# A change to a kernel

A Trainium2 kernel in Tile. Each change is traced through the code before it is run; then its result is given, and at the end why.

## The inputs

From the reference program:

~~~python
D_MODEL = 2048
BATCH = 1
SEQ = 256
DEPTH = 2
GRID_W = 64
CTX_LEN = 256
N_MIXERS = 3
EXPAND = 2
D_BRANCH = EXPAND * D_MODEL
FNET_GROUPS = 16
FNET_GROUP_DIM = D_BRANCH // FNET_GROUPS
ATTN_HEAD_DIM = 64
ATTN_Q_HEADS = D_BRANCH // ATTN_HEAD_DIM
ATTN_KV_HEADS = 8
ATTN_GROUP = ATTN_Q_HEADS // ATTN_KV_HEADS
WINDOW = 128
ATTN_BLOCK = 128
ROPE_BASE = 10000.0
GMLP_CHUNK = 128
GMLP_GROUPS = 16
GMLP_GROUP_DIM = D_BRANCH // GMLP_GROUPS
EPS = 1e-6
NEG_INF = -1e30
kernel_name = 'hybrid_fnet_swa_gmlp_prefix_dit'
_drawn_inputs = setup_inputs
def setup_inputs(seed: int = 0) -> dict:
    key = jax.random.key(seed)
    ks = jax.random.split(key, 18)
    n_of = [len(range(m, DEPTH, N_MIXERS)) for m in range(N_MIXERS)]
    kvw2 = 2 * ATTN_KV_HEADS * ATTN_HEAD_DIM
    def nrm(k, shape, s):
        return jax.random.normal(k, shape, jnp.float32) * s
    return {
        'x': nrm(ks[0], (BATCH, SEQ, D_MODEL), 1.0),
        'c': nrm(ks[1], (BATCH, D_MODEL), 1.0),
        'ctx': nrm(ks[2], (BATCH, CTX_LEN, D_MODEL), 1.0),
        'c_ctx': nrm(ks[3], (D_MODEL,), 1.0),
        'norm_g': 1.0 + nrm(ks[4], (DEPTH, D_MODEL), 0.02),
        'ada_w': nrm(ks[5], (DEPTH, D_MODEL, 3 * D_MODEL), 0.5 * D_MODEL ** -0.5),
        'ada_b': nrm(ks[6], (DEPTH, 3 * D_MODEL), 0.02),
        'w_out': nrm(ks[7], (DEPTH, D_BRANCH, D_MODEL), D_BRANCH ** -0.5),
        'fnet_w_in': nrm(ks[8], (n_of[0], D_MODEL, 2 * D_BRANCH), D_MODEL ** -0.5),
        'fnet_w_mix': nrm(ks[9], (n_of[0], FNET_GROUPS, FNET_GROUP_DIM, FNET_GROUP_DIM), FNET_GROUP_DIM ** -0.5),
        'attn_w_in': nrm(ks[10], (n_of[1], D_MODEL, 2 * D_BRANCH + kvw2), D_MODEL ** -0.5),
        'attn_sink': nrm(ks[11], (n_of[1], ATTN_Q_HEADS), 0.5),
        'gmlp_w_in': nrm(ks[12], (n_of[2], D_MODEL, 3 * D_BRANCH), D_MODEL ** -0.5),
        'gmlp_w_s': nrm(ks[13], (n_of[2], GMLP_GROUPS, GMLP_CHUNK, GMLP_CHUNK), GMLP_CHUNK ** -0.5),
        'gmlp_b_s': 1.0 + nrm(ks[14], (n_of[2], GMLP_GROUPS, GMLP_CHUNK), 0.02),
        'gmlp_ln_g': 1.0 + nrm(ks[15], (n_of[2], D_BRANCH), 0.02),
        'gmlp_ln_b': nrm(ks[16], (n_of[2], D_BRANCH), 0.02),
        'final_g': 1.0 + nrm(ks[17], (D_MODEL,), 0.02),
    }
def setup_inputs(seed=0):
    import zlib
    import numpy as np
    out = dict(_drawn_inputs(seed))
    spreads = {}
    factors = {'ctx': 4.084, 'norm_g': 8.0, 'ada_b': 4.499, 'attn_sink': 8.0, 'final_g': 2.823}
    for name, (base, spread) in spreads.items():
        noise = np.random.default_rng([zlib.crc32(name.encode()), seed]).standard_normal(out[name].shape)
        drawn = base * np.exp(spread * noise) if base else spread * noise
        out[name] = __import__('jax').numpy.asarray(drawn.astype(out[name].dtype))
    for name, factor in factors.items():
        out[name] = (out[name] * factor).astype(out[name].dtype)
    return out
~~~

## The kernel

This version passes the check below. Parts that the changes do not touch are left out, as marked.

~~~python
from contextlib import ExitStack, nullcontext
import numpy as np
import concourse.bass as bass
import concourse.tile as tile
from concourse import mybir
from concourse._compat import with_exitstack
from concourse.masks import make_identity
F32 = mybir.dt.float32
F32R = mybir.dt.float32r
AF = mybir.ActivationFunctionType
ALU = mybir.AluOpType
AX = mybir.AxisListType
P = 128
D = 2048
KT = D // P
DB = 4096
NB = DB // P
N = 256
G = 16
GD = 256
NE = 6
EPS = 1e-6
@with_exitstack
def tile_dit(ctx: ExitStack, tc: tile.TileContext, a: dict, out: bass.AP):
    nc = tc.nc
    V, S, PE, GP = nc.vector, nc.scalar, nc.tensor, nc.gpsimd
    const = ctx.enter_context(tc.tile_pool(name="const", bufs=1))
    rawp = ctx.enter_context(tc.tile_pool(name="raw", bufs=3))
    wsp = ctx.enter_context(tc.tile_pool(name="ws", bufs=6))
    actp = ctx.enter_context(tc.tile_pool(name="act", bufs=20))
    pp = ctx.enter_context(tc.tile_pool(name="ps", bufs=8, space=bass.MemoryType.PSUM))
    dram = ctx.enter_context(tc.tile_pool(name="dram", bufs=1, space=bass.MemoryType.DRAM))
    def psum():
        return pp.tile([P, 512], F32, tag="ps", name="ps")
    def raw(src, q=None):
        t = rawp.tile([P, D], F32, tag="raw", name="raw")
        n = src.shape[-1]
        last_dma[0] = (q or nc.sync).dma_start(t[:, :n], src).ins
        return t
    last_dma = [None]
    def act(dt=F32):
        return actp.tile([P, 512], dt, tag="act", name="act")
    def cload(name, shape, q=None, pool=const):
        t = pool.tile(shape, F32, tag=name, name=name)
        (q or nc.gpsimd).dma_start(t, a[name])
        return t
    def split(h, l, src):
        S.copy(h, src)
        V.tensor_tensor(l, src, h.bitcast(F32), op=ALU.subtract)
    def ws(name, dt=F32):
        return wsp.tile([P, 1024], dt, tag="ws", name=name)
    def half_split(t, i):
        h, l = ws("wh", F32R), ws("wl", F32R)
        cast[0] = S.copy(h, t[:, i * 1024 : (i + 1) * 1024]).ins
        V.tensor_tensor(l, t[:, i * 1024 : (i + 1) * 1024], h.bitcast(F32), op=ALU.subtract)
        return h, l
    cast = [None]
    def ws_split(t):
        return [half_split(t, i) for i in range(2)]
    def mm3(o, wh, wl, xh, xl, start, stop):
        PE.matmul(o, wh, xh, start=start, stop=False)
        PE.matmul(o, wh, xl, start=False, stop=False)
        return PE.matmul(o, wl, xh, start=False, stop=stop).ins
    epsd = const.tile([P, 1], F32, name="epsd")
    GP.memset(epsd, EPS)
    def root(r, v, t, src, bias=None, between=lambda: None):
        first = S.activation(t, src, AF.Sqrt, bias=epsd if bias is None else bias, scale=1.0 / D).ins
        vi = V.tensor_scalar(v, src, 1.0 / D, EPS if bias is None else bias, op0=ALU.mult, op1=ALU.add).ins
        with tc.issue_after(vi):
            between()
        V.reciprocal(r, t)
        V.tensor_tensor(t, r, r, op=ALU.mult)
        V.scalar_tensor_tensor(t, t, -0.5, v, op0=ALU.mult, op1=ALU.mult)
        return first, V.scalar_tensor_tensor(r, t, 1.5, r, op0=ALU.add, op1=ALU.mult).ins
    ident = const.tile([P, P], F32, name="ident")
    make_identity(nc, ident)
    ones = const.tile([P, 1], F32, name="ones")
    GP.memset(ones, 1.0)
    mhalf = const.tile([P, 4], F32, name="mhalf")
    GP.memset(mhalf, -0.5)
    def bcast_rows(r4, dst):
        o = psum()
        for t in range(4):
            PE.matmul(o[:, t * P : (t + 1) * P], r4[:, t : t + 1].broadcast_to([P, P]), ident, start=True, stop=True)
        S.copy(dst, o)
    gs0 = const.tile([P, KT, 2], F32, name="gs0")
    sh0 = const.tile([P, KT, 2], F32, name="sh0")
    gt0 = const.tile([P, KT, 2], F32, name="gt0")
    gs1 = const.tile([P, KT, 2], F32, name="gs1")
    sh1 = const.tile([P, KT, 2], F32, name="sh1")
    gt1 = const.tile([P, KT, 1], F32, name="gt1")
# ... lines 92 to 95 left out
    root_set = const.tile([P, 1], F32, name="root_set")
    S.activation(root_set, epsd, AF.Sqrt)
    sel = const.tile([P, 2], F32, name="sel")
    V.tensor_reduce(sel, ident.rearrange("p (c s) -> p s c", s=32)[:, 0:2, :], axis=AX.X, op=ALU.add)
    def load_uh(g, kh, ld=raw):
        v = ld(a["wu"][g, kh])[:, : 8 * 2 * 127].rearrange("p (k s c) -> p k s c", k=8, s=2)
        m = wsp.tile([P, 8, 127], F32, tag="ws", name="wm")
        V.tensor_tensor(m, v[:, :, 0, :], v[:, :, 1, :], op=ALU.subtract)
        V.tensor_tensor(v[:, :, 0, :], v[:, :, 0, :], v[:, :, 1, :], op=ALU.add)
        return v[:, :, 0, :], m
    def wf(name, dt=F32):
        return wfp.tile([P, 1024], dt, tag="wf", name=name)
    def split_uh(v, m, nms=("m", "p")):
        fl = {}
        for nm, t in [(nm, {"m": m, "p": v}[nm]) for nm in nms]:
            l, h = (wf(f"w{nm}{x}", F32R)[:, : 8 * 127].rearrange("p (k c) -> p k c", k=8) for x in "lh")
            split(h, l, t)
            fl[nm] = (h, l)
        return fl
    def raw_u(src):
        ucnt[0] += 1
        if ucnt[0] % 4:
            return raw(src)
        t = rawu.tile([P, D], F32, tag="rawu", name="rawu")
        nc.sync.dma_start(t[:, : src.shape[-1]], src)
        return t
    ucnt = [0]
    def load_u(g):
        return [split_uh(*f) for f in [load_uh(g, kh, raw_u) for kh in range(2)]]
    lay0 = ctx.enter_context(ExitStack())
    adap = lay0.enter_context(tc.tile_pool(name="ada", bufs=1))
    hxp = lay0.enter_context(tc.tile_pool(name="hx", bufs=14))
    c32 = adap.tile([P, KT, 32], F32, name="c32")
# ... lines 129 to 131 left out
    def hxt(dt=F32):
        return hxp.tile([P, 512], dt, tag="hx", name="hx")
    def h_tile(k):
        return hxt(F32R) if k in outer else act(F32R)
    r_bc = adap.tile([P, 512], F32, name="r_bc")
# ... lines 137 to 140 left out
    sx = sta.enter_context(tc.tile_pool(name="sx", reuse_waits="tile", bufs=1))
    zd = [dram.tile([P, 512], F32, name=f"zd{b}") for b in range(NE)]
    wu0 = []
    with tc.tile_pool(name="st", reuse_waits="tile", bufs=1, side="right") as st, ExitStack() as sts:
        dm = sx.tile([P, 2, N], F32, name="dm")
        ss = st.tile([P, 4, 4], F32, name="ss")
        rr = st.tile([P, 4], F32, name="rr")
        f0 = st.tile([P, KT, 2], F32, name="f0")
        sh16 = st.tile([P, KT, 2], F32, name="sh16")
# ... lines 150 to 152 left out
        def raw_st(src):
            n = ring[0] % ring[1]
            ring[0] += 1
            if n < 3:
                t = rawp.tile([P, D], F32, tag="raw", name="raw")
            elif n < 5:
                t = st.tile([P, D], F32, tag="raw2", name="raw2", bufs=2)
            else:
                t = r3[0].tile([P, D], F32, tag="raw3", name="raw3")
            load(t[:, : src.shape[-1]], src)
            return t
        def load(dst, src):
            with tc.issue_after(last_dma[0]) if last_dma[0] else nullcontext():
                last_dma[0] = nc.sync.dma_start(dst, src).ins
        extp = []
        def ext(dt=F32):
            return extp[0].tile([P, 512], dt, tag="ext", name="ext")
# ... lines 170 to 174 left out
        def ada_load(n):
            i, which, kg = strips[n]
            adat[n] = raw_st(a["awp"][which, i, kg])
        for t in range(4):
            xn.append(sx.tile([P, D], F32, tag="xn", name="xn", bufs=4))
# ... lines 180 to 186 left out
        def pinned():
            return tc.issue_after(pe_end[0]) if pe_end[0] else nullcontext()
        def square(t, n=2, b=0):
            w = 2048 // n
            for c, f in enumerate((S, V)):
                dump = wsp.tile([P, 1024], F32, tag="ws", name="dump")[:, 0:w]
                x = xn[t][:, (b + c) * w : (b + c + 1) * w]
                o = ss[:, t, b + c : b + c + 1]
                if f is S:
                    S.activation(dump, x, AF.Square, accum_out=o)
                else:
                    V.tensor_tensor_reduce(dump, x, x, 1.0, 0.0, ALU.mult, ALU.add, o)
        def norm(s, between=lambda: None, under=lambda: None):
            q = slice(2 * s, 2 * s + 2)
            s2 = st.tile([P, 2], F32, name=f"s2{s}")
            with tc.issue_after(rend[0]) if s else nullcontext():
                V.tensor_reduce(s2, ss[:, q, 0 : 2 if s else 4], axis=AX.X, op=ALU.add)
            v, r, t = (st.tile([P, 2], F32, name=f"r{n}{s}") for n in "vrt")
            chain = root(r, v, t, s2, None, between)[1]
            dh = sx.tile([P, 2, N], F32R, name=f"dh{s}")
            dl = sx.tile([P, 2, N], F32R, name=f"dl{s}")
# ... lines 208 to 217 left out
        def xsplit(t, c):
            h, l = (sx.tile([P, 512], F32R, tag=f"xs{j}", name=f"xs{j}", bufs=4) for j in range(2))
            split(h, l, xn[t][:, c * 512 : (c + 1) * 512])
            xs[t, c] = (h, l)
        def dft(s, c):
            xv = [xs.pop((2 * s + tt, c)) for tt in range(2)]
            dh, dl = dd[s]
            for kp in (2 * c, 2 * c + 1):
                o = psum()
                for kk in range(2):
                    for tt in range(2):
                        q = slice((kp % 2) * N + kk * P, (kp % 2) * N + (kk + 1) * P)
                        pe_end[0] = mm3(o[:, kk * N : (kk + 1) * N], xv[tt][0][:, q], xv[tt][1][:, q], dh[:, tt, :], dl[:, tt, :], tt == 0, tt == 1)
                rawx[kp][s] = act()
                S.copy(rawx[kp][s], o)
        xT = [[None, None] for _ in range(8)]
        def turn_x(s, kps):
            o = {kp: psum() for kp in kps}
            for tt in range(2):
                for kp in kps:
                    for kk in range(2):
                        pe_end[0] = PE.transpose(o[kp][:, kk * N + tt * P : kk * N + (tt + 1) * P], xn[2 * s + tt][:, (2 * kp + kk) * P : (2 * kp + kk + 1) * P], ident).ins
            return o
        def copy_x(s, kp, o):
            xT[kp][s] = hxt() if kp < 4 else act()
            if kp % 2:
                S.copy(xT[kp][s], o)
            else:
                V.tensor_copy(xT[kp][s], o)
        def x_load(kp):
            t = xT[kp][1] = hxt()
            load(t.rearrange("p (k n) -> p k n", k=2), a["xT"][:, 2 * kp : 2 * kp + 2, N : 2 * N])
# ... lines 250 to 264 left out
        def rows_of(which):
            r = st.tile([P, 512], F32, tag="rows", name="rows")
            S.copy(r, oa.pop(which))
            return r
        def turn():
# ... lines 270 to 276 left out
            mod = st.tile([P, 4, 2], F32, tag="mod", name="mod")
# ... lines 278 to 284 left out
        def z_load(i):
            if i:
                t = [wf("wr"), wf("wr"), (ws if i == 2 else wf)("wr")]
            else:
                t = [sx.tile([P, D], F32, tag="xn", name="xn", bufs=4) for _ in range(2)]
                t = [t[0][:, 0:1024], t[0][:, 1024:2048], t[1][:, 0:1024]]
            for j in range(2):
                load(t[j], a["wz0"][i, :, j * 1024 : (j + 1) * 1024])
            load(t[2].rearrange("p (b c) -> p b c", b=NE - 4), a["wz"][0 : NE - 4, :, i * 512 : (i + 1) * 512].rearrange("b p c -> p b c"))
            return t
        def z_split(i, t):
            h, l = ((wf if i % 2 else ws)(n, F32R) for n in ("wh", "wl"))
            split(h, l, t)
            return h, l
        def z_w(i, t, half):
            p = z_split(i, t[half])
            if half == 0:
                q = z_split(i, t[2])
                zb[i] = [tuple(x[:, b * 512 : (b + 1) * 512] for x in q) for b in range(NE - 4)]
            for j in (2 * half, 2 * half + 1):
                zw[4 * i + j] = [
                    *(tuple(t[:, (j % 2) * 512 + b * P : (j % 2) * 512 + (b + 1) * P] for t in p) for b in range(4)),
                    *(tuple(t[:, j * P : (j + 1) * P] for t in q) for q in zb[i]),
                ]
# ... lines 309 to 311 left out
        def z_x(k):
            h, l = (ext(F32R), ext(F32R)) if k else (hxt(F32R), hxt(F32R))
            for s in range(2):
                q = slice(s * N, (s + 1) * N)
                t = xT[k // 2][s][:, (k % 2) * N : (k % 2 + 1) * N]
                V.scalar_tensor_tensor(t, t, gs0[:, k, s : s + 1], r_bc[:, q], op0=ALU.mult, op1=ALU.mult)
                S.activation(h[:, q], t, AF.Identity, bias=sh0[:, k, s : s + 1])
                z_l[k] = V.scalar_tensor_tensor(l[:, q], t, sh0[:, k, s : s + 1], h[:, q].bitcast(F32), op0=ALU.add, op1=ALU.subtract).ins
            zx[k] = (h, l)
        def z_step(k, bs=range(NE)):
            if not zo:
                zo.extend(psum() for _ in range(NE))
            with pinned():
                for b in bs:
                    pe_end[0] = mm3(zo[b], *zw[k][b], *zx[k], k == 0, k == KT - 1)
            if NE - 1 in bs:
                zx.pop(k)
# ... lines 329 to 408 left out
        wfp = us.enter_context(tc.tile_pool(name="wfp", reuse_waits="tile", bufs=8))
        extp.append(sts.enter_context(tc.tile_pool(name="extp", reuse_waits="tile", bufs=10, side="right")))
        r3.append(sts.enter_context(tc.tile_pool(name="raw3", reuse_waits="tile", bufs=1, side="right")))
        ub = us.enter_context(tc.tile_pool(name="ub", reuse_waits="tile", bufs=1))
        ch = ub.tile([P, 4, P], F32R, name="ch")
        cl = ub.tile([P, 4, P], F32R, name="cl")
        ring[:] = 0, 6
        for i in range(4):
            for j in range(4):
# ... lines 418 to 436 left out
                if i == 2 and j == 2:
                    cst = wsp.tile([P, 4, P], F32, tag="ws", name="cst")
# ... lines 439 to 450 left out
    uc = us.enter_context(tc.tile_pool(name="uc", reuse_waits="tile", bufs=2, side="right"))
    mk = cload("mk", [96, G], pool=adap)
    wsr = wsp.tile([P, 512], F32, tag="ws", name="wsr")
# ... lines 454 to 459 left out
    ua = us.enter_context(tc.tile_pool(name="ua", reuse_waits="tile", bufs=2))
    def load_m(g):
        m = uc.tile([P, 2, GD], F32, tag="m", name="m", bufs=1) if g else wsp.tile([P, 2, GD], F32, tag="ws", name="m")
        (nc.scalar if g else nc.gpsimd).dma_start(m, a["wm"][g])
        mt = wsp.tile([P, 2, GD], F32, tag="ws", name="mt")
        lr = uc.tile([P, 2, GD], F32R, tag="ml", name="ml")
        mh = uc.tile([P, 2, GD], F32R, tag="mh", name="mh")
# ... lines 467 to 477 left out
        pqh = ua.tile([P, 512], F32R, tag="pqh", name="pqh")
        pql = ua.tile([P, 512], F32R, tag="pql", name="pql")
        split(pqh, pql, o)
        sp = ua.tile([96, GD], F32R, tag="sp", name="sp")
# ... lines 482 to 485 left out
    fd = [dram.tile([P, 512], F32, name=f"fd{b}") for b in range(NB)]
    rawu = us.enter_context(tc.tile_pool(name="rawu", reuse_waits="tile", bufs=1))
    up = us.enter_context(tc.tile_pool(name="up", reuse_waits="tile", bufs=2))
    asp = up.tile([96, 2, 130], F32R, name="asp", bufs=1)
    for g in range(G):
        w = load_u(g) if g else wu0
        if g == 0:
            am = []
            for i in range(2):
                mh = up.tile([P, 2, P], F32R, name=f"mh{i}", bufs=1)
                ml = up.tile([P, 2, P], F32R, name=f"ml{i}", bufs=1)
# ... lines 497 to 503 left out
        def part(xs, ks=range(KT)):
            for nm, c0, c1 in xs:
                if nm not in oa:
                    oa[nm] = psum()[0:127, 0 : 2 * (c1 - c0)].rearrange("p (s j) -> p s j", s=2)
            for k in ks:
                for nm, c0, c1 in xs:
                    wh, wl = w[k // 8][nm]
                    h, l = hx[k]
                    mm3(oa[nm], wh[:, k % 8, :], wl[:, k % 8, :], h[:, :, c0:c1], l[:, :, c0:c1], k == 0, k == KT - 1)
# ... lines 513 to 517 left out
        if g == 0:
# ... lines 519 to 522 left out
            osl = up.tile([32, 2, 130], F32, name="osl", bufs=1)
            S.copy(osl, o2[32:64])
            osp = up.tile([32, 2, 130], F32, name="osp", bufs=1)
# ... lines 526 to 537 left out
        ph = up.tile([127, 2, 130], F32R, tag="aph", name="aph")
        pl = up.tile([127, 2, 130], F32R, tag="apl", name="apl")
        split(ph, pl, oa["p"])
        def mix(g=g, mh=mh, ml=ml, ph=ph, pl=pl, pqh=pqh, pql=pql, sp=sp):
            for db in range(2):
# ... lines 543 to 551 left out
                gsb = up.tile([P, 2, P], F32, tag="gsb", name="gsb")
                S.copy(gsb, gv)
                ft = up.tile([P, 2, N], F32, tag="ft", name="ft")
# ... lines 555 to 561 left out
    def ada_done(i):
        layer, which, dst = ((0, 2, gt0), (1, 1, gs1), (1, 0, sh1), (1, 2, gt1))[i]
        ns = dst.shape[-1]
        V.tensor_tensor(dst, acc[:, i, 0, :, 0:ns], acc[:, i, 1, :, 0:ns], op=ALU.add)
        V.tensor_tensor(dst, dst, adab[:, layer, which, :, 0:ns], op=ALU.add)
        if (layer, which) == (1, 1):
            V.scalar_tensor_tensor(dst, dst, 1.0, ng[:, 1], op0=ALU.add, op1=ALU.mult)
    def ada_jobs():
        for pieces in ((0,), (1, 2, 3)):
            for kh in range(2):
                cb = adat.tile([P, 2, 1024], F32, tag="cb", name="cb")
# ... lines 573 to 589 left out
    adat = lay0.enter_context(tc.tile_pool(name="adat", bufs=1))
    junk = adat.tile([P, 1024], F32, name="junk")
    acc = adat.tile([P, 4, 2, KT, 2], F32, name="acc")
    with tc.tile_pool(name="yp", reuse_waits="tile", bufs=32) as ypool:
        ys = []
        for b in range(NB):
            y = ypool.tile([P, 512], F32, tag="y", name="y")
# ... lines 597 to 599 left out
        def make_hs(k):
            xt = act()
            hs_end[2] = nc.gpsimd.dma_start(xt, a["xT"][:, k, :]).ins
            h, l = h_tile(k), h_tile(k)
            for s in range(2):
                q = slice(s * N, (s + 1) * N)
                t = xt[:, q]
                V.scalar_tensor_tensor(t, t, gs0[:, k, s : s + 1], r_bc[:, q], op0=ALU.mult, op1=ALU.mult)
                hs_end[1] = S.activation(h[:, q], t, AF.Identity, bias=sh0[:, k, s : s + 1]).ins
                hs_end[0] = V.scalar_tensor_tensor(l[:, q], t, sh0[:, k, s : s + 1], h[:, q].bitcast(F32), op0=ALU.add, op1=ALU.subtract).ins
            hs.append((h, l))
        with tc.tile_pool(name="zp", reuse_waits="tile", bufs=2) as zp:
            def z_out(b, o):
                y = ys[b]
                z = zp.tile([P, 512], F32, tag="z", name="z")
                S.activation(z, o, AF.Silu)
                V.tensor_tensor(y, y, z, op=ALU.mult)
                if b >= NE + 4:
                    with tc.issue_after(hs_end[0]) if b < NE + 8 else nullcontext():
                        for _ in range(2 if b % 4 == 2 else 1):
                            next(ada)
            o4 = [psum() for _ in range(4)]
            for kg in range(4):
                wr = rawp.tile([P, D], F32, tag="raw", name="raw")
# ... lines 624 to 641 left out
            for b in range(NE):
                z = zp.tile([P, 512], F32, tag="z", name="z")
# ... lines 644 to 658 left out
        def y_split0(i):
            for j in range(2):
                h, l = hxt(F32R), hxt(F32R)
                split(h, l, ys[i % 16 * 2 + j])
                yy[i, j] = (h, l)
# ... lines 664 to 686 left out
        for i in range(32):
# ... lines 688 to 700 left out
            if i == 31:
                kv_raw = raw(a["wkv"][0])
                kv_h = wsp.tile([P, 1024], F32R, tag="ws", name="wh")
                kv_l = wsp.tile([P, 1024], F32R, tag="ws", name="wl")
# ... lines 705 to 713 left out
    x1d = dram.tile([2, P, D], F32, name="x1d")
    gated = dram.tile([1, D], F32, name="gated")
    vd = dram.tile([8, 32, 16, 64], F32, name="vd")
    def x1_turn(tb, c):
        o = psum()
        for j in range(4):
            p_end[0] = PE.transpose(o[:, j * P : (j + 1) * P], x1[c * 4 + j][:, tb * P : (tb + 1) * P], ident).ins
        turned.append((tb, c, o))
    def x1_out(tb, c, o, pool=None):
        t = pool.tile([P, 512], F32, tag="xo", name="xo", bufs=4) if pool else act()
        S.copy(t, o)
        nc.scalar.dma_start(x1d[tb, :, c * 512 : (c + 1) * 512], t)
# ... lines 726 to 728 left out
    gr = const.tile([KT, P], F32, name="gr")
# ... lines 730 to 737 left out
        for _ in range(2):
# ... lines 739 to 744 left out
    qr, qv, qt = (const.tile([P, 4], F32, name=f"q{n}") for n in "rvt")
# ... lines 746 to 750 left out
        for _ in range(2):
            x1_out(*turned.pop(0))
    with tc.issue_after(p_end[0]):
        for tb in range(2):
# ... lines 755 to 765 left out
        for tb in range(2):
            x1_turn(tb, 3)
    lay0.close()
    l1c = ctx.enter_context(tc.tile_pool(name="l1c", reuse_waits="tile", bufs=1))
# ... lines 770 to 772 left out
    nsink = l1c.tile([P, 64], F32, name="nsink")
    V.tensor_scalar(nsink, sink, -1.0, None, op0=ALU.mult)
    def roped(dst, src, tb, pool, tag="rt", eng=V):
        t2 = pool.tile([P, 512], F32, tag=tag, name="rt")
        sv = src.rearrange("p (h d) -> p h d", d=64)
        eng.tensor_tensor(dst.rearrange("p (h d) -> p h d", d=64), sv, rope[:, 0, tb, :].unsqueeze(1).broadcast_to([P, 8, 64]), op=ALU.mult)
        s4 = src.rearrange("p (h a t i) -> p h a t i", a=2, t=2, i=16)
        t4 = t2.rearrange("p (h a t i) -> p h a t i", a=2, t=2, i=16)
        sn = rope[:, 1, tb, :].rearrange("p (a t i) -> p a t i", a=2, t=2)
        for t in range(2):
            eng.tensor_tensor(t4[:, :, :, t, :], s4[:, :, :, 1 - t, :], sn[:, :, t, :].unsqueeze(1).broadcast_to([P, 8, 2, 16]), op=ALU.mult)
        eng.tensor_tensor(dst, dst, t2, op=ALU.add)
    with tc.tile_pool(name="h1", reuse_waits="tile", bufs=16) as h1p:
        hx1 = []
        kT = []
        with tc.tile_pool(name="kvp", reuse_waits="tile", bufs=2) as kvp:
            hc1 = []
            for k in range(KT):
                hx = h1p.tile([P, 512], F32R, tag="h1", name="h1")
                hc = kvp.tile([P, 512], F32R, tag="h1c", name="h1c", bufs=16)
                t = kvp.tile([P, 512], F32, tag="ht", name="ht")
# ... lines 794 to 821 left out
            for tb in range(4):
                t = kvp.tile([P, 512], F32, tag="v", name="v", bufs=4)
# ... lines 824 to 826 left out
                t = kvp.tile([P, 512], F32, tag="kr", name="kr", bufs=4)
# ... lines 828 to 841 left out
        oA, curw, kg1, yh = [], [None], [0], []
        with tc.tile_pool(name="ye", reuse_waits="tile", bufs=6) as yep, ExitStack() as ats:
            at = ats.enter_context(tc.tile_pool(name="at", reuse_waits="tile", bufs=2))
# ... lines 845 to 847 left out
            def w1_next():
                n = kg1[0]
                kg1[0] += 1
                if n % 2 == 0:
                    raw1[0] = raw(a["wo1a"][n // 2])
                return half_split(raw1[0], n % 2)
            def y_split(k):
                if k < 6:
                    t = yep.tile([P, 512], F32R, tag='ye', name='ye')
                elif k < 14 or 26 <= k < 28:
                    t = act(F32R)
                else:
                    t = (h1p if k < 26 else fin[0]).tile([P, 512], F32R, tag="h1" if k < 26 else "ys", name="ys", bufs=16 if k < 26 else 6)
                split(t[:, 0:N], t[:, N : 2 * N], y1[k // 2][:, (k % 2) * N : (k % 2 + 1) * N])
                yh.append(t)
            def o1_step(k, os_, wh, wl):
                while len(yh) <= min(k + 2, NB - 1) and (len(yh) < 28 or fin):
                    y_split(len(yh))
                for tb in range(2):
                    mm3(os_[tb], yh[k][:, tb * P : (tb + 1) * P], yh[k][:, N + tb * P : N + (tb + 1) * P], wh, wl, k == 0, k == NB - 1)
            now, posts, rests, turns = [-1], [], [], {}
            def prep_kk(hk):
                kkh = at.tile([P, 512], F32R, tag="kkh", name="kkh")
                kkl = at.tile([P, 512], F32R, tag="kkl", name="kkl")
                b = (hk % 2) * 64
                src = kT[hk // 2][b : b + 64, :]
                with tc.issue_after(kk_hold[0]) if hk < 2 else nullcontext():
                    for c in (0, 64):
                        S.copy(kkh[c : c + 64, :], src)
                for c in (0, 64):
                    (GP if hk else V).tensor_tensor(kkl[c : c + 64, :], src, kkh[b : b + 64, :].bitcast(F32), op=ALU.subtract)
                kk[hk] = (kkh, kkl)
            def finish_q(hk, oq):
                qr = []
                for tb in range(2):
# ... lines 883 to 885 left out
                    else:
                        t0 = act()
                        S.copy(t0, oq[tb])
                        roped(t, t0, tb, actp, "act", GP)
                    qr.append(t)
                if now[0] < 0:
# ... lines 892 to 898 left out
            def q_turn(p2, qr):
                o = psum()
                for pr in range(2):
                    for tb in range(2):
                        c = (p2 * 2 + pr) * P
                        PE.transpose(o[:, (pr * 2 + tb) * P : (pr * 2 + tb + 1) * P], qr[tb][:, c : c + P], ident)
                return o
            def q_cast(hk, p2, o):
                qa = at.tile([P, 512], F32R, tag="qa", name="qa")
                qb = at.tile([P, 512], F32R, tag="qb", name="qb")
                S.copy(qa[0:64, :], o[0:64, :])
                S.copy(qb[64:128, :], o[64:128, :])
                def low():
                    V.tensor_tensor(qa[64:128, :], o[0:64, :], qa[0:64, :].bitcast(F32), op=ALU.subtract)
                    V.tensor_tensor(qb[0:64, :], o[64:128, :], qb[64:128, :].bitcast(F32), op=ALU.subtract)
                qq[hk, p2] = (qa, qb)
                second(low)
            def units():
# ... lines 917 to 923 left out
                for kind, n in order:
                    if kind == "q":
                        oq = []
                        for kg in range(4):
                            for i in range(2):
                                yield kind, n, kg * 2 + i, oq
                    elif kind == "o":
                        yield kind, n, 0, None
                    else:
# ... lines 933 to 940 left out
            def prep(u):
                kind, n, i, _ = u
                if kind == "o":
                    if i == 1:
                        return None
                    return w1_next()
                src = (kind, n, i // 2)
                if src not in raws1:
                    raws1[src] = raw(a["wq"][n, i // 2] if kind == "q" else a["wz1"][n])
                return half_split(raws1[src], i % 2)
            ready = {}
            def w_cast(n):
                if n >= len(ulist) or n in ready:
                    return
                kind, b, i, _ = ulist[n]
# ... lines 956 to 960 left out
                else:
# ... lines 962 to 964 left out
                    t, i = raws1[src], i % 2
                h = ws("wh", F32R)
                cast[0] = S.copy(h, t[:, i * 1024 : (i + 1) * 1024]).ins
                ready[n] = [h, None, t[:, i * 1024 : (i + 1) * 1024]]
            def w_low(n):
                if n < len(ulist) and ready[n][1] is None:
                    ready[n][1] = ws("wl", F32R)
                    V.tensor_tensor(ready[n][1], ready[n][2], ready[n][0].bitcast(F32), op=ALU.subtract)
            def w_prep(n):
                w_cast(n)
                w_low(n)
            def second(f):
                if now[0] < 0:
                    f()
                else:
                    rests.append((now[0], f))
            def post(f):
                if now[0] < 0:
                    f()
                else:
                    posts.append((now[0] + 1, f))
            def emit_unit():
# ... lines 987 to 993 left out
                if kind == "o":
                    if n == 0 and i == 0:
                        oA.extend([psum(), psum()])
                    for i in range(2):
                        o1_step(n * 2 + i, oA, *(t[:, i * 512 : (i + 1) * 512] for t in w))
                    return
                wh, wl = w
                if kind == "q":
                    if i == 0:
                        o += [psum(), psum()]
                    for j in range(2):
                        k = i * 2 + j
                        q = slice(j * 512, (j + 1) * 512)
                        for tb in range(2):
                            mm3(o[tb], hx1[k][:, tb * P : (tb + 1) * P], hx1[k][:, N + tb * P : N + (tb + 1) * P], wh[:, q], wl[:, q], k == 0, k == KT - 1)
                    if i == 7:
                        post(lambda: finish_q(n, o))
                else:
                    if i == 0:
                        o.append(psum())
                    for k in range(i * 8, i * 8 + 8):
                        q = slice((k % 8) * P, (k % 8 + 1) * P)
                        for part in (0, 1) if k < KT - 1 else (1, 0):
                            if part == 0:
                                PE.matmul(o[0], wh[:, q], hx1[k], start=k == 0, stop=k == KT - 1)
                            else:
                                PE.matmul(o[0][:, 0:N], wl[:, q], hx1[k][:, 0:N], start=False, stop=False)
                    if i == 1:
                        post(lambda: finish_z(n, o[0]))
            def finish_z(n, o):
                if n % 4 == 0:
                    szs[n // 4] = at.tile([P, 4, N], F32, tag="th", name="th", bufs=1)
                th = szs[n // 4][:, n % 4, :]
                zs = at.tile([P, N], F32, tag="zs", name="zs", bufs=3)
                S.copy(zs, o[:, N : 2 * N])
                def total():
                    V.tensor_tensor(zs, o[:, 0:N], zs, op=ALU.add)
                    S.activation(th, zs, AF.Tanh, scale=0.5)
                    rests.append((now[0] + 1, lambda: V.scalar_tensor_tensor(th, th, 1.0, zs, op0=ALU.add, op1=ALU.mult)))
                second(total)
            pts, hds = {}, {}
            def s_mm(i):
# ... lines 1036 to 1040 left out
                for tb in range(2):
                    o = psum()
                    st = q2[:, (pr * 2 + tb) * P : (pr * 2 + tb + 1) * P]
                    PE.matmul(o, st, kkh, start=True, stop=False)
                    PE.matmul(o, st, kkl, start=False, stop=True)
                    so.append(o)
                hds[i] = so
            def s_max(i):
                so = hds[i]
                mx = at.tile([P, 2], F32, tag="mx", name="mx")
                for tb in range(2):
                    V.tensor_tensor_reduce(so[tb], so[tb], mask[:, tb, :], -0.125, nsink[:, i : i + 1], ALU.add, ALU.min, mx[:, tb : tb + 1])
                hds[i] = mx, so
            def s_exp(i):
                mx, so = hds[i]
                pt = at.tile([P, 2, 512], F32, tag="p", name="p")
                sm = at.tile([P, 2], F32, tag="sm", name="sm")
                es = at.tile([P, 2], F32, tag="es", name="es")
                for tb in range(2):
                    S.activation(pt[:, tb, :], so[tb], AF.Exp, bias=mx[:, tb : tb + 1], scale=-1.0, accum_out=sm[:, tb : tb + 1])
                S.activation(es, mx, AF.Exp, bias=sink[:, i : i + 1])
                hds[i] = pt, sm, es
            def s_norm(i):
                pt, sm, es = hds.pop(i)
                V.tensor_tensor(sm, sm, es, op=ALU.add)
                V.reciprocal(sm, sm)
                for tb in range(2):
                    S.activation(pt[:, tb, :], pt[:, tb, :], AF.Copy, scale=sm[:, tb : tb + 1])
                pts[i] = pt
            pall = at.tile([P, 2, 16, 4, 2, 32], F32, tag="pall", name="pall", bufs=1)
            vrep = [None]
            def load_v(hk):
                vrep[0] = at.tile([P, 16, 64], F32, tag="vr", name="vr", bufs=1)
                for b in range(4):
                    nc.gpsimd.dma_start(vrep[0][b * 32 : b * 32 + 32], vd[hk])
            def x_turn(i):
                V.transpose(pall[:, i % 2, :, i // 2 % 4].rearrange("p b t i -> p t b i"), pts.pop(i).rearrange("p t (b j) -> p t b j", j=32))
            def stage_o(oo, half):
                for b in range(half * 8, half * 8 + 8):
                    for hh in range(2):
                        for g in range(4):
                            q = slice(g * 32, g * 32 + 32)
                            PE.matmul(oo[g][hh * 64 : hh * 64 + 64, 0:N], vrep[0][q, b, :], pall[q, hh, b].rearrange("p k t i -> p (k t i)"), start=b == 0, stop=b == 15)
            def emit_y(hk, oo):
                th = szs.pop(hk)
                for p2 in range(2):
                    y1.append(act())
                    for g in range(4):
                        dst, z = (x.rearrange("p k (t g i) -> p k t g i", t=2, g=4)[:, :, :, g, :] for x in (y1[-1].rearrange("p (k n) -> p k n", k=2), th[:, p2 * 2 : p2 * 2 + 2]))
                        src = oo[g][:, p2 * P : (p2 + 1) * P].rearrange("p (k t i) -> p k t i", k=2, t=2)
                        V.scalar_tensor_tensor(dst, src, 0.5, z, op0=ALU.mult, op1=ALU.mult)
# ... lines 1092 to 1099 left out
            def run(jobs):
                for p in [p for p in jobs if p[0] <= now[0]]:
                    jobs.remove(p)
                    p[1]()
            early = (16, 24, 32, 40, 48, 56)
            share = (1, 2, 2, 2, 2, 2, 2, 2)
            with tc.manual_schedule(engines=engines):
# ... lines 1107 to 1113 left out
                for i in range(64):
                    now[0], m = i, share[i % 8] + (i > 61 or i == 2)
                    oo = None
                    s_max(i)
# ... lines 1118 to 1127 left out
                    run(rests)
                    if i % 8 == 0 and i:
                        oo = [psum() for _ in range(4)]
                        stage_o(oo, 0)
# ... lines 1132 to 1138 left out
                    if i in early:
                        while len(yh) < 2 * early.index(i) + 2:
                            y_split(len(yh))
                    for _ in range(m - 1):
                        w_low(pos[0] + 2)
# ... lines 1144 to 1155 left out
            with tc.tile_pool(name="fin", reuse_waits="tile", bufs=1) as fp:
                fin.append(fp)
                gbc = fp.tile([P, D], F32, name="gbc")
                nc.gpsimd.dma_start(gbc, gated.broadcast_to([P, D]))
                x2 = []
                for tb in range(2):
                    x2.append([act() for _ in range(4)])
                    for c in range(4):
                        nc.gpsimd.dma_start(x2[tb][c], x1d[tb, :, c * 512 : (c + 1) * 512])
                fg = fp.tile([P, D], F32, name="fg")
                nc.gpsimd.dma_start(fg, a["fg"].broadcast_to([P, D]))
                ss = fp.tile([P, 10], F32, name="ss")
                def evac(tb, cb, o):
                    q, t, x = slice(cb * 512, (cb + 1) * 512), act(), x2[tb][cb]
                    V.tensor_tensor(t, o, gbc[:, q], op=ALU.mult)
                    V.tensor_tensor(x, x, t, op=ALU.add)
                    S.activation(t, x, AF.Square, accum_out=ss[:, tb * 4 + cb : tb * 4 + cb + 1])
                    GP.tensor_tensor(x, x, fg[:, q], op=ALU.mult)
                def part(tb, j, o):
                    q, t, x = slice(1536 + j * 256, 1792 + j * 256), act()[:, 0:256], x2[tb][3][:, j * 256 : (j + 1) * 256]
                    V.tensor_tensor(t, o, gbc[:, q], op=ALU.mult)
                    V.tensor_tensor(x, x, t, op=ALU.add)
                    S.activation(t, x, AF.Square, accum_out=ss[:, 8 + j : 9 + j])
                def known(tb, w, src, b):
                    t = fp.tile([P, 1], F32, tag=f"kn{w}{tb}", name="kn")
                    if w > 1:
                        V.tensor_reduce(t, src, axis=AX.X, op=ALU.add)
                        src = t
                    u = fp.tile([P, 1], F32, tag=f"ku{w}{tb}", name="ku")
                    V.tensor_scalar(u, src, 1.0 / D, b, op0=ALU.mult, op1=ALU.add)
                    return u
                for k in range(28, NB, 2):
                    w = w1_next()
                    for i in range(2):
# ... lines 1190 to 1193 left out
                for kg in range(16):
                    w = ws_split(raw(a["wo1b"][kg]))
                    for j in range(2):
                        k = kg * 2 + j
                        wh, wl = w[j]
                        for tb in range(2):
                            for c in range(2):
                                q = slice(c * 512, (c + 1) * 512)
                                mm3(o[tb][c], yh[k][:, tb * P : (tb + 1) * P], yh[k][:, N + tb * P : N + (tb + 1) * P], wh[:, q], wl[:, q], k == 0, k == NB - 1)
                for tb in range(2):
                    for c in range(2):
                        evac(tb, 1 + c, o[tb][c])
                o = [psum() for _ in range(2)]
                def step(k, tb, wh, wl, q=slice(0, 512)):
                    mm3(o[tb][:, q], yh[k][:, tb * P : (tb + 1) * P], yh[k][:, N + tb * P : N + (tb + 1) * P], wh[:, q], wl[:, q], k == 0, k == (NB - 1, NB - 5)[tb])
                def finish(tb, col, base):
                    r, v, t = (fp.tile([P, 1], F32, name=f"f{n}{tb}") for n in "rvt")
                    root(r, v, t, ss[:, col : col + 1], base)
                    if tb:
                        scale(0, first[0], (0, 1, 3))
                        scale(1, r, (2, 0, 3, 1))
                    else:
                        scale(0, r, (2,))
                        first.append(r)
                first = []
                def scale(tb, r, cs):
                    for c in cs:
                        t = x2[tb][c]
                        if c == 3 and tb:
                            V.scalar_tensor_tensor(t, t, r, fg[:, c * 512 : (c + 1) * 512], op0=ALU.mult, op1=ALU.mult)
                        elif c == 2 or tb and c == 1:
                            V.tensor_scalar(t, t, r, None, op0=ALU.mult)
                        else:
                            S.activation(t, t, AF.Copy, scale=r)
                        (nc.scalar if tb and c == 1 else nc.sync).dma_start(out[tb * P : (tb + 1) * P, c * 512 : (c + 1) * 512], t)
                held = []
                for kg in range(8):
                    t = raw(a["wo1c"][kg])
                    if kg < 5:
                        w = [(h[:, q], l[:, q]) for h, l in ws_split(t) for q in (slice(0, 512), slice(512, 1024))]
                    else:
                        w = []
                        for i in range(2):
                            if kg * 2 + i < 13:
                                for j in range(2):
                                    h, l = act(F32R), act(F32R)
                                    split(h, l, t[:, (i * 2 + j) * 512 : (i * 2 + j + 1) * 512])
                                    w.append((h, l))
                            else:
                                h, l = half_split(t, i)
                                w += [(h[:, q], l[:, q]) for q in (slice(0, 512), slice(512, 1024))]
                    for j in range(4):
                        step(kg * 4 + j, 0, *w[j])
                        if kg < 5:
                            step(kg * 4 + j, 1, *w[j])
                        else:
                            held.append((kg * 4 + j, w[j]))
                evac(0, 3, o[0])
                base = [known(tb, 3, ss[:, tb * 4 : tb * 4 + 3], EPS) for tb in range(2)]
                S.activation(ss[:, 9:10], epsd, AF.Sqrt)
                finish(0, 3, base[0])
                for k, w in held[:-4]:
                    step(k, 1, *w)
                t, x = act(), x2[1][3]
                V.tensor_tensor(t, o[1], gbc[:, 1536:2048], op=ALU.mult)
                V.tensor_tensor(x, x, t, op=ALU.add)
                for j in range(2):
                    oh = psum()[:, 0:256]
                    for i, (k, (wh, wl)) in enumerate(held[-4:]):
                        q = slice(j * 256, (j + 1) * 256)
                        mm3(oh, yh[k][:, P : 2 * P], yh[k][:, N + P : 2 * N], wh[:, q], wl[:, q], i == 0, i == 3)
                    part(1, j, oh)
                    if j == 0:
                        last = known(1, 1, ss[:, 8:9], base[1][:, 0:1])
                finish(1, 9, last)
def _perm():
    j = np.arange(N)
    return np.where(j <= 128, j, 384 - j)
def _tables():
# ... lines 1273 to 1291 left out
    an = (pos[:, :, None] * inv[None, None, :]).astype(f64)
    cs = np.stack([np.cos(an), np.cos(an)], 2).reshape(N, 64)
    sn = np.stack([-np.sin(an), np.sin(an)], 2).reshape(N, 64)
    t["rope"] = np.stack([cs, sn]).reshape(2, 2, P, 64).transpose(2, 0, 1, 3)
    q0, q1 = tok[:P], tok[P:]
    mask = np.zeros((P, 2, 512), f64)
# ... lines 1298 to 1302 left out
def _layout(i):
# ... lines 1304 to 1307 left out
    xp = np.concatenate([x[perm], ctx[perm]], 0)
    m["x2"] = xp
    m["xT"] = ac(xp.T.reshape(KT, P, 512).transpose(1, 0, 2))
    feat = lambda v: v.reshape(v.shape[:-1] + (-1, P))
    m["cc"] = ac(np.stack([i["c"][0].reshape(KT, P), i["c_ctx"].reshape(KT, P)], -1).transpose(1, 0, 2))
    b = i["ada_b"].reshape(2, 3, KT, P).transpose(3, 0, 1, 2)
# ... lines 1314 to 1328 left out
    m["wz0"] = ac(wf[:, DB : DB + 512].reshape(4, 4, P, 512).transpose(0, 2, 1, 3).reshape(4, P, D))
    m["wz"] = ac(wf[:, DB + 512 :].reshape(KT, P, NB - 4, P).transpose(2, 1, 0, 3).reshape(NB - 4, P, D))
    wo = i["w_out"][0]
    m["wo0"] = ac(wo.reshape(16, 2, P, 2, 1024).transpose(3, 0, 2, 1, 4).reshape(2, 16, P, D))
# ... lines 1333 to 1337 left out
    m["wq"] = ac(wa[:, :DB].reshape(4, 4, P, 8, 512).transpose(3, 0, 2, 1, 4).reshape(8, 4, P, D))
    m["wz1"] = ac(wa[:, DB + 1024 :].reshape(KT, P, NB, P).transpose(2, 1, 0, 3).reshape(NB, P, D))
    w1 = i["w_out"][1]
    for nm, c0, kn, cn in (("wo1a", 0, 4, 512), ("wo1b", 512, 2, 1024), ("wo1c", 1536, 4, 512)):
        m[nm] = ac(w1[:, c0 : c0 + cn].reshape(NB // kn, kn, P, cn).transpose(0, 2, 1, 3).reshape(NB // kn, P, D))
    m["sink"] = ac(np.broadcast_to(i["attn_sink"][0], (P, 64)))
    m["fg"] = ac(i["final_g"].reshape(1, D))
    return m
_OUT = (N, D)
def kernel(**inputs):
    import concourse.bacc as bacc
    from concourse.bass_utils import run_bass_kernel_spmd
    inputs = {k: np.asarray(v) for k, v in inputs.items()}
    arrays = _layout(inputs)
    nc = bacc.Bacc("TRN2", target_bir_lowering=False, num_devices=1)
    aps = {k: nc.dram_tensor(f"in_{k}", v.shape, F32, kind="ExternalInput").ap() for k, v in arrays.items()}
    out = nc.dram_tensor("out_0", _OUT, F32, kind="ExternalOutput").ap()
    with tile.TileContext(nc, schedule_with_timeline_sim=True) as tc:
        tile_dit(tc, aps, out)
    r = run_bass_kernel_spmd(nc, [{f"in_{k}": v for k, v in arrays.items()}], core_ids=[0])
    return r.results[0]["out_0"][np.argsort(_perm())][None]
~~~

## The check

Each version is built for the chip and then run in the instruction-level simulator with its race detector on. The run must end, and the outputs must be finite and agree with the reference within bounds. A version can fail by a data race, a semaphore race, a deadlock, NaN or inf, wrong values, a read of memory that it has not written, or a refusal by the build. The simulator fills memory that was never written with NaN and refuses most reads of bytes that still belong to an earlier tile. Tile gives a tile its slot at its first write; tiles of one tag take their slots in the order in which the code first writes them, while other ready work may be reordered; a deadlock over slots is found when the kernel is built.

## Change 1, to the kernel above

~~~diff
--- before.py
+++ after.py
@@ -1165,17 +1165,22 @@
                 fg = fp.tile([P, D], F32, name="fg")
                 nc.gpsimd.dma_start(fg, a["fg"].broadcast_to([P, D]))
                 ss = fp.tile([P, 10], F32, name="ss")
+                def add(x, o, q):
+                    V.tensor_tensor(o, o, gbc[:, q], op=ALU.mult)
+                    V.tensor_tensor(x, x, o, op=ALU.add)
+                def square(x, n):
+                    dump = fp.tile([P, 512], F32, tag="dump", name="dump", bufs=2)
+                    S.activation(dump[:, 0 : x.shape[-1]], x, AF.Square, accum_out=ss[:, n : n + 1])
                 def evac(tb, cb, o):
-                    q, t, x = slice(cb * 512, (cb + 1) * 512), act(), x2[tb][cb]
-                    V.tensor_tensor(t, o, gbc[:, q], op=ALU.mult)
-                    V.tensor_tensor(x, x, t, op=ALU.add)
-                    S.activation(t, x, AF.Square, accum_out=ss[:, tb * 4 + cb : tb * 4 + cb + 1])
-                    GP.tensor_tensor(x, x, fg[:, q], op=ALU.mult)
+                    q, x = slice(cb * 512, (cb + 1) * 512), x2[tb][cb]
+                    add(x, o, q)
+                    square(x, tb * 4 + cb)
+                    if cb < 3:
+                        GP.tensor_tensor(x, x, fg[:, q], op=ALU.mult)
                 def part(tb, j, o):
-                    q, t, x = slice(1536 + j * 256, 1792 + j * 256), act()[:, 0:256], x2[tb][3][:, j * 256 : (j + 1) * 256]
-                    V.tensor_tensor(t, o, gbc[:, q], op=ALU.mult)
-                    V.tensor_tensor(x, x, t, op=ALU.add)
-                    S.activation(t, x, AF.Square, accum_out=ss[:, 8 + j : 9 + j])
+                    x = x2[tb][3][:, j * 256 : (j + 1) * 256]
+                    add(x, o, slice(1536 + j * 256, 1792 + j * 256))
+                    square(x, 8 + j)
                 def known(tb, w, src, b):
                     t = fp.tile([P, 1], F32, tag=f"kn{w}{tb}", name="kn")
                     if w > 1:
@@ -1205,23 +1210,15 @@
                         evac(tb, 1 + c, o[tb][c])
                 o = [psum() for _ in range(2)]
                 def step(k, tb, wh, wl, q=slice(0, 512)):
-                    mm3(o[tb][:, q], yh[k][:, tb * P : (tb + 1) * P], yh[k][:, N + tb * P : N + (tb + 1) * P], wh[:, q], wl[:, q], k == 0, k == (NB - 1, NB - 5)[tb])
+                    return mm3(o[tb][:, q], yh[k][:, tb * P : (tb + 1) * P], yh[k][:, N + tb * P : N + (tb + 1) * P], wh[:, q], wl[:, q], k == 0, k == (NB - 1, NB - 5)[tb])
                 def finish(tb, col, base):
                     r, v, t = (fp.tile([P, 1], F32, name=f"f{n}{tb}") for n in "rvt")
                     root(r, v, t, ss[:, col : col + 1], base)
-                    if tb:
-                        scale(0, first[0], (0, 1, 3))
-                        scale(1, r, (2, 0, 3, 1))
-                    else:
-                        scale(0, r, (2,))
-                        first.append(r)
-                first = []
-                def scale(tb, r, cs):
-                    for c in cs:
+                    for c in (2, 0, 3, 1):
                         t = x2[tb][c]
-                        if c == 3 and tb:
+                        if c == 3:
                             V.scalar_tensor_tensor(t, t, r, fg[:, c * 512 : (c + 1) * 512], op0=ALU.mult, op1=ALU.mult)
-                        elif c == 2 or tb and c == 1:
+                        elif c == 2:
                             V.tensor_scalar(t, t, r, None, op0=ALU.mult)
                         else:
                             S.activation(t, t, AF.Copy, scale=r)
@@ -1243,7 +1240,7 @@
                                 h, l = half_split(t, i)
                                 w += [(h[:, q], l[:, q]) for q in (slice(0, 512), slice(512, 1024))]
                     for j in range(4):
-                        step(kg * 4 + j, 0, *w[j])
+                        tb0_end = step(kg * 4 + j, 0, *w[j])
                         if kg < 5:
                             step(kg * 4 + j, 1, *w[j])
                         else:
@@ -1252,16 +1249,16 @@
                 base = [known(tb, 3, ss[:, tb * 4 : tb * 4 + 3], EPS) for tb in range(2)]
                 S.activation(ss[:, 9:10], epsd, AF.Sqrt)
                 finish(0, 3, base[0])
-                for k, w in held[:-4]:
-                    step(k, 1, *w)
-                t, x = act(), x2[1][3]
-                V.tensor_tensor(t, o[1], gbc[:, 1536:2048], op=ALU.mult)
-                V.tensor_tensor(x, x, t, op=ALU.add)
+                with tc.issue_after(tb0_end):
+                    for k, w in held[:-4]:
+                        held_end = step(k, 1, *w)
+                add(x2[1][3], o[1], slice(1536, 2048))
                 for j in range(2):
                     oh = psum()[:, 0:256]
-                    for i, (k, (wh, wl)) in enumerate(held[-4:]):
-                        q = slice(j * 256, (j + 1) * 256)
-                        mm3(oh, yh[k][:, P : 2 * P], yh[k][:, N + P : 2 * N], wh[:, q], wl[:, q], i == 0, i == 3)
+                    if True:
+                        for i, (k, (wh, wl)) in enumerate(held[-4:]):
+                            q = slice(j * 256, (j + 1) * 256)
+                            held_end = mm3(oh, yh[k][:, P : 2 * P], yh[k][:, N + P : 2 * N], wh[:, q], wl[:, q], i == 0, i == 3)
                     part(1, j, oh)
                     if j == 0:
                         last = known(1, 1, ss[:, 8:9], base[1][:, 0:1])
~~~

### Trace

**Step 1. The hunks in order.**
- `add(x, o, q)`: new. It multiplies the PSUM tile `o` by `gbc` in place, then adds `o` into `x`.
- `square(x, n)`: new. It squares into a `dump` tile ([P, 512] F32, 2 slots, pool `fp`) and accumulates into column `n` of `ss`.
- `evac` and `part`: they no longer take an `act()` tile. `evac` multiplies by `fg` on GpSimd only for `cb < 3`.
- `step`: now returns the last matmul.
- `finish`: `scale` and `first` are gone. Each token block scales its own four chunks in the order 2, 0, 3, 1.
- `tb0_end`: holds the last matmul of each token-block-0 step.
- `with tc.issue_after(tb0_end):` now surrounds the steps over `held[:-4]`.
- The temporary `t = act()` for `x2[1][3]` becomes `add`. The last loop gains `if True:`, and `held_end` is recorded but not read in the printed lines.

**Step 2. Is the in-place PSUM multiply legal?**
`V.tensor_tensor(o, o, gbc[:, q], op=ALU.mult)` has one PSUM input and one SBUF input and writes fp32 to PSUM. The PSUM page of the Trainium skill allows VectorE 4-byte writes there and at most one PSUM tensor input. The second instruction reads `x` from SBUF and `o` from PSUM, again one PSUM input. No later matmul accumulates onto a multiplied `o`. `o[1]` stops at `k == NB - 5`, which is 27, and k = 28..31 go to separate `oh` tiles that start at `i == 0`. Write then read is a tile dependency, so the operands and the order hold.

**Step 3. Is `dump` written and sized right?**
`x.shape[-1]` is 512 in `evac` and 256 in `part`, both within 512. Each call writes `dump`, and nothing reads it. The growth is 2 × 2 KiB per partition. The pools visible at this point are raw 24, ws 24, act 40, h1 32 and ye 12 KiB, plus `fp` with 16 KiB for `gbc` and `fg` and up to 12 KiB for `ys`. The remainder is partly left out, so the total cannot be formed, but the visible sum of about 160 KiB leaves ample room.

**Step 4. Is `fg` applied exactly once to each chunk?**
For chunks 1 and 2, `evac` multiplies by `fg` on GpSimd, and `finish` then applies only `r`. Chunk 0 is evacuated in left-out lines, whose `evac` behaviour for `cb < 3` is unchanged. For chunk 3 of block 0, `evac(0, 3, o[0])` now skips GpSimd, and `finish` takes `if c == 3:` with `scalar_tensor_tensor` by `r` and `fg`. Chunk 3 of block 1 never had the GpSimd multiply, and `finish` supplies it. Each chunk gets `fg` once.

**Step 5. Are the statistics columns intact?**
Block 0 uses columns 0..2 through `known`, with column 3 in `finish(0, 3, base[0])`. Block 1 uses 4..6, then 8 through `last`, then 9. The warm-up `S.activation(ss[:, 9:10], epsd, AF.Sqrt)` precedes `part(1, 1, oh)` in the code, and both write tracked bytes, so the accumulator value lands last. In `finish`, the loop variable `t` shadows the scratch `t` only after `root` has used it. These values are right.

**Step 6. What does the new edge forbid?**
`tb0_end` is overwritten on every `step(kg * 4 + j, 0, *w[j])`, so after the loop it is the token-block-0 matmul for k = 31. `held` takes entries for kg = 5, 6, 7, which are k = 20..31, and `held[:-4]` is k = 20..27. Each of those block-1 matmuls must now be issued after block 0's k = 31 matmul. Before, k = 20 of block 1 needed only its weights, its `yh` tile and `o[1]` after k = 19, so the scheduler could place it early. Does any earlier instruction need that early placement?

**Step 7. Count the `act` slots, of which there are `bufs=20`.**
Long-lived holders when the last loop begins:
- `x2`: 2 × 4 = 8 tiles, read until `finish`.
- `yh` for k = 6..13: 8 tiles, from `elif k < 14`.
- `yh` for k = 26, 27: 2 tiles, from `26 <= k < 28`.

That makes 18. For kg < 5, weights come from `ws_split`, not `act`, and both blocks are stepped at once. The last readers of `yh` 6..13 are therefore the steps of kg = 1..3, and those 8 slots become free. Held afterwards: 8 + 2 = 10. Free: 10.

**Step 8. Run the last three trips.**
The test is `if kg * 2 + i < 13:`.
- kg = 5, i = 0, 1: values 10 and 11, both true. Each i makes two pairs `h, l = act(F32R), act(F32R)`, so 8 tiles for k = 20..23. Held: 18.
- kg = 6, i = 0, j = 0: value 12, true. Two tiles for k = 24. Held: 20, full.
- kg = 6, i = 0, j = 1: two more tiles for k = 25. A demand of 22 meets 20 slots.
- kg = 6, i = 1 and kg = 7 use `half_split`: 2 + 4 = 6 `ws` tiles, exactly that tag's 6 slots.

The `act` count exceeds the ring of the passing code as well. There it resolves by reordering: block 1's k = 20 matmuls are ready while `split` for k = 25 waits, so the scheduler may issue them, and they release k = 20's `h` and `l`. The next tiles then take those slots.

**Step 9. Can anything else release a slot before k = 25 is written?**
- k = 20..24 pairs: last read by block-1 steps inside `with tc.issue_after(tb0_end):`, hence after block 0's k = 31.
- `yh` 26 and 27: read by block 0's k = 26, 27 and by block 1's held steps for the same k, which fall under the same edge.
- `x2[0]`: released by `finish(0, ...)` after `evac(0, 3, o[0])`, which needs the complete block-0 sum through k = 31.
- `x2[1]`: later still.

Block 0's k = 31 in turn follows block 0's k = 25. They accumulate into the same `o[0]` with `start` only at k = 0, and k = 25's matmuls read the unwritten `h` and `l`. The cycle is: k = 25's `h` waits for a slot; the slot waits for held block-1 matmuls; those wait for `tb0_end`; `tb0_end` waits for k = 25's matmuls.

**Step 10. Do the removed `act()` uses in `evac` and `part` relieve this?**
They removed temporaries. The tile in `evac(0, 3, ...)` came after k = 31, and those in the evacuations of chunks 1 and 2 were short-lived, before this loop. None belongs to the 22. The printed `manual_schedule` block ends before pool `fin`, and `issue_after` adds its edge to every PE instruction traced inside, so the held steps cannot escape it. The shortage of two slots stands.

**Step 11. Weighing.**
The arithmetic, the PSUM operands and the `fg` placement hold. The ordering edge removes the only release path for `act` slots while 22 tiles are wanted from 20. This does not depend on timing, and slot deadlocks are found when the kernel is built, ahead of any simulated value. The forecast is a deadlock at build. The remaining doubt is the left-out part of the final section.

Verdict before the run: it deadlocks (chance of passing: 6 in 100).

### Result

The version deadlocked.

~~~text
DeadlockException: Deadlock detected!
Tile act_16640 (needed by I-16642, InstTensorCopy from kernel.py::48) is waiting for a slot of tag 'act' (without tag= or offset=, a tile's tag is its name) of pool 'act' (bufs=20); all of that tag's slots are held by act_15609, act_15618, act_15789, act_15790, act_15791, act_15792, act_15797, act_15798, act_15799, act_15800, act_16606, act_16607, act_16610, act_16611, act_16614, act_16615, act_16618, act_16619, act_16636, act_16637.
If the tiles on a line above must be live at the same time, raise bufs= for their tag or give some of them another tag.
  line 1352, in kernel: with tile.TileContext(nc, schedule_with_timeline_sim=True) as tc:
~~~

## Trying a fix

Steps 7 to 9 found it: `act_16640` is the high half of k = 25, and the twenty holders of bufs=20 match 8 `x2`, 2 `yh` and 10 weight tiles. A repair can house k = 25's pair elsewhere; tag `ys` has 6 slots and serves only k = 28..31.

~~~diff
--- before.py
+++ after.py
@@ -1234,5 +1234,8 @@
                             if kg * 2 + i < 13:
                                 for j in range(2):
-                                    h, l = act(F32R), act(F32R)
+                                    if kg * 2 + i == 12 and j == 1:
+                                        h, l = (fp.tile([P, 512], F32R, tag="ys", name="wy", bufs=6) for _ in range(2))
+                                    else:
+                                        h, l = act(F32R), act(F32R)
                                     split(h, l, t[:, (i * 2 + j) * 512 : (i * 2 + j + 1) * 512])
                                     w.append((h, l))
~~~

Held `act` tiles stay at 20 and the `ys` tag reaches exactly 6 with four `yh` tiles and this pair, so every split up to k = 31 can be written before the held steps run, and `tb0_end` stays. No space is added. The six `ws` tiles of k = 26..31 fill their tag exactly. The risk is a left-out line that takes another `act`, `ys` or `ws` tile, or a value fault that the deadlock hid. Chance of passing: 88 in 100.

The patched version passed the check.

The run confirms that moving k = 25's pair into two spare `ys` slots ends the deadlock, with every line of the change kept. It does not show how the matmuls interleave, and the patched version was not run on a chip. The patch cures the fault and adds no order; it gives up only the spare room: `act` and `ys` are then both full. Tag `h1`, where `y_split` fills 12 of 16 slots, is another place the code shows.

## Why change 1 failed

The deciding rule is that slot demand is weighed against the order of release: a ring may be asked for more tiles than it has only if some holder's last access, write or read, can finish before the excess tile is needed. It follows from the slot rules under "The check", from the Tile page, where a tile's release depends on all its accessors, and from the code. Before the change, the block-1 steps over `held[:-4]` carried no edge, so they could likely run early and give pairs back.

On a chip. The build stops while the instructions are being ordered, so no program exists and nothing reaches a chip.

The trace in hindsight. Steps 6 to 9 decided it, and they hold: the edge's source, the live tiles at each trip and the pair left without a slot. Step 10 rightly set the removed temporaries aside.

Step 4's chunk 0 rested on left-out lines. The holders agree in number with the count of steps 7 and 8, so no left-out line needs to hold an `act` slot there. The failing build did not settle the doubts about the in-place PSUM multiply, `dump` and `fg`. The patched version keeps those lines and passed, so the check accepted them there. The early issue in step 8 that saved the first kernel is inferred from its passing, and no run shows the order.

To carry over. When an ordering edge is added to instructions that are the last readers of tiles in a shared tag, count that tag's live tiles up to the edge's source instruction. If the source depends on a tile beyond `bufs`, and every holder is released only behind the edge, the build deadlocks.
